# A change to a kernel

A Trainium2 kernel in Tile. Each change is traced through the code before it is run; then its result is given, and at the end why.

## The inputs

From the reference program:

~~~python
D_MODEL = 1024
BATCH = 1
SEQ = 512
DEPTH = 1
DEC_BATCH = 1
DEC_SEQ = 1024
PAST_LEN = 128
HEAD_DIM = 64
ATTN_HEADS = 8
ATTN_WIDTH = ATTN_HEADS * HEAD_DIM
DILATION_PATTERNS = ((128, 1), (512, 4), (2048, 16))
ATTN_BLOCK = 64
ROPE_THETA = 10000.0
GLA_HEADS = 4
GLA_DK = 64
GLA_DV = 128
GLA_KW = GLA_HEADS * GLA_DK
GLA_VW = GLA_HEADS * GLA_DV
GLA_GATE_RANK = 16
GLA_TAU = 16.0
GLA_CHUNK = 64
MIX_WIDTH = ATTN_WIDTH + GLA_VW
D_FF = -(-8 * D_MODEL // (3 * 256)) * 256
EPS = 1e-6
MASK_VALUE = -1e30
SPLIT_SIZES = (ATTN_WIDTH, ATTN_WIDTH, ATTN_WIDTH, GLA_KW, GLA_KW, GLA_VW, GLA_VW, GLA_GATE_RANK, GLA_GATE_RANK)
IN_COLS = sum(SPLIT_SIZES)
kernel_name = "hybrid_dilated_attn_gla_encoder"
_drawn_inputs = setup_inputs
def setup_inputs(seed: int = 0) -> dict:
    key = jax.random.key(seed)
    ks = jax.random.split(key, 16)
    f32 = jnp.float32
    nrm = lambda k, shape, scale: jax.random.normal(k, shape, f32) * scale
    return {
        "x_prompt": nrm(ks[0], (BATCH, SEQ, D_MODEL), 1.0),
        "x_sample": nrm(ks[1], (DEC_BATCH, DEC_SEQ, D_MODEL), 1.0),
        "norm1_g": 1.0 + nrm(ks[2], (DEPTH, D_MODEL), 0.02),
        "w_in": nrm(ks[3], (DEPTH, D_MODEL, IN_COLS), D_MODEL ** -0.5),
        "gate_up_fwd": nrm(ks[4], (DEPTH, GLA_GATE_RANK, GLA_KW), GLA_GATE_RANK ** -0.5),
        "gate_bias_fwd": nrm(ks[5], (DEPTH, GLA_KW), 0.1),
        "gate_up_bwd": nrm(ks[6], (DEPTH, GLA_GATE_RANK, GLA_KW), GLA_GATE_RANK ** -0.5),
        "gate_bias_bwd": nrm(ks[7], (DEPTH, GLA_KW), 0.1),
        "gla_norm_g": 1.0 + nrm(ks[8], (DEPTH, GLA_VW), 0.02),
        "w_out": nrm(ks[9], (DEPTH, MIX_WIDTH, D_MODEL), MIX_WIDTH ** -0.5),
        "norm2_g": 1.0 + nrm(ks[10], (DEPTH, D_MODEL), 0.02),
        "w_gate": nrm(ks[11], (DEPTH, D_MODEL, D_FF), D_MODEL ** -0.5),
        "w_up": nrm(ks[12], (DEPTH, D_MODEL, D_FF), D_MODEL ** -0.5),
        "w_down": nrm(ks[13], (DEPTH, D_FF, D_MODEL), D_FF ** -0.5),
        "final_norm_g": 1.0 + nrm(ks[14], (D_MODEL,), 0.02),
    }
def setup_inputs(seed=0):
    import zlib
    import numpy as np
    out = dict(_drawn_inputs(seed))
    spreads = {}
    factors = {'norm1_g': 3.055,
     'gate_bias_fwd': 3.949,
     'gate_bias_bwd': 4.168,
     'gla_norm_g': 6.898,
     'norm2_g': 4.208,
     'final_norm_g': 2.873}
    for name, (base, spread) in spreads.items():
        noise = np.random.default_rng([zlib.crc32(name.encode()), seed]).standard_normal(out[name].shape)
        drawn = base * np.exp(spread * noise) if base else spread * noise
        out[name] = jnp.asarray(drawn.astype(out[name].dtype))
    for name, factor in factors.items():
        out[name] = (out[name] * factor).astype(out[name].dtype)
    return out
~~~

## The kernel

This version passes the check below.

~~~python
from contextlib import ExitStack
import numpy as np
import concourse.bass as bass
import concourse.tile as tile
from concourse import mybir
from concourse._compat import with_exitstack
F32 = mybir.dt.float32
F32R = mybir.dt.float32r
BF16 = mybir.dt.bfloat16
U32 = mybir.dt.uint32
AF = mybir.ActivationFunctionType
ALU = mybir.AluOpType
AX = mybir.AxisListType
PSUM = bass.MemoryType.PSUM
DRAM = bass.MemoryType.DRAM
P = 128
D = 1024
KD = D // P
FF = 2816
NF = FF // P
EPS = 1e-6
NEG = -1e30
ROT = 64
class Seq:
    def __init__(self, name, S, rot, x, y, rope, mask):
        self.name, self.S, self.rot, self.x, self.y = name, S, rot, x, y
        self.T = S // P
        self.rope_src, self.mask_src = rope, mask
    def rows(self, j):
        t = j * P - self.rot
        if t >= 0:
            return [(0, t, P)]
        return [(0, t + self.S, -t), (-t, 0, P + t)]
@with_exitstack
def tile_trunk(ctx: ExitStack, tc: tile.TileContext, a: dict):
    nc = tc.nc
    seqs = [
        Seq("a", 512, 0, a["x_prompt"], a["y_prompt"], a["c_rope_a"], a["c_mask_a"]),
        Seq("b", 1024, ROT, a["x_sample"], a["y_sample"], a["c_rope_b"], a["c_mask_b"]),
    ]
    dram = ctx.enter_context(tc.tile_pool(name="dram", bufs=1, space=DRAM))
    x2d = [dram.tile([s.S, D], F32, name=f"x2d_{s.name}") for s in seqs]
    cst = ctx.enter_context(tc.tile_pool(name="cst", bufs=1))
    ident = cst.tile([P, P], F32, name="ident")
    nc.sync.dma_start(out=ident, in_=a["c_ident"])
    nhalf = cst.tile([P, 2], F32, name="nhalf")
    nc.vector.memset(nhalf, -0.5)
    def rms_rstd(pool, ss, n, width, nm):
        ms = pool.tile([P, n], F32, tag="ms", name=f"ms_{nm}")
        nc.vector.tensor_scalar(out=ms, in0=ss, scalar1=1.0 / width, scalar2=EPS, op0=ALU.mult, op1=ALU.add)
        rs = pool.tile([P, n], F32, tag="rs", name=f"rs_{nm}")
        nc.gpsimd.tensor_tensor(out=rs, in0=ms, in1=nhalf[:, 0:n], op=ALU.pow)
        return rs
    def split(h, l, src):
        nc.scalar.copy(out=h, in_=src)
        nc.vector.tensor_tensor(out=l, in0=src, in1=h.bitcast(F32), op=ALU.subtract)
    def split_scaled(h, l, src, g):
        nc.scalar.mul(out=h, in_=src, mul=g)
        nc.vector.scalar_tensor_tensor(
            out=l, in0=src, scalar=g, in1=h.bitcast(F32), op0=ALU.mult, op1=ALU.subtract
        )
    def mm3(out, xs, ws, n=KD):
        for k in range(n):
            (xh, xl), (wh, wl) = xs(k), ws(k)
            nc.tensor.matmul(out, xh, wh, start=(k == 0), stop=False)
            nc.tensor.matmul(out, xh, wl, start=False, stop=False)
            nc.tensor.matmul(out, xl, wh, start=False, stop=(k == n - 1))
    def merge(x, y):
        n, m = len(x), len(y)
        if not n or not m:
            return x + y
        out, b = [], 0
        for a in range(n):
            out.append(x[a])
            while b < m and (b + 1) * n <= (a + 1) * m:
                out.append(y[b])
                b += 1
        return out + y[b:]
    with ExitStack() as m:
        E = m.enter_context
        cm = E(tc.tile_pool(name="cm", bufs=1))
        w_p = E(tc.tile_pool(name="w", bufs=16))
        u_p = E(tc.tile_pool(name="u", bufs=11))
        s_p = E(tc.tile_pool(name="sp", bufs=14))
        hn_p = E(tc.tile_pool(name="hn", bufs=16))
        t_p = E(tc.tile_pool(name="tp", bufs=3))
        acc_p = E(tc.tile_pool(name="acc", bufs=2, space=PSUM))
        sc_p = E(tc.tile_pool(name="sc", bufs=3, space=PSUM))
        tr_p = E(tc.tile_pool(name="tr", bufs=2, space=PSUM))
        pv_p = E(tc.tile_pool(name="pv", bufs=1, space=PSUM))
        mixd = [dram.tile([KD, P, s.S], F32, name=f"mixd_{s.name}") for s in seqs]
        vd = dram.tile([4, 1024, P], F32, name="vd")
        lsed = dram.tile([4, 2, 2, 2, 512], F32, name="lsed")
        w_in = a["w_in"][0]
        nc.scalar.preload_act_table_set("natural_log_exp_and_others")
        g1 = cm.tile([P, KD], F32, name="g1")
        nc.sync.dma_start(out=g1, in_=a["norm1_g"][0].rearrange("(k p) -> p k", p=P))
        hn = {"a": {}, "b": {}}
        def norm_tile(s, j):
            xs = []
            ss = t_p.tile([P, 2], F32, tag="ss", name="ss")
            junk = s_p.tile([P, D], BF16, tag="s", name="junk")
            for q in range(2):
                xt = s_p.tile([P, 512], F32, tag="s", name=f"x_{s.name}{j}")
                for p0, t0, n in s.rows(j):
                    nc.sync.dma_start(out=xt[p0:p0 + n], in_=s.x[0, t0:t0 + n, 512 * q:512 * q + 512])
                nc.scalar.activation(out=junk[:, 512 * q:512 * q + 512], in_=xt, func=AF.Square,
                                     accum_out=ss[:, q:q + 1])
                xs.append(xt)
            nc.vector.tensor_tensor(out=ss[:, 0:1], in0=ss[:, 0:1], in1=ss[:, 1:2], op=ALU.add)
            rs = rms_rstd(t_p, ss[:, 0:1], 1, D, f"n1{s.name}{j}")
            h = hn_p.tile([P, KD, P], F32R, tag="hn", name=f"hnh_{s.name}{j}")
            l = hn_p.tile([P, KD, P], F32R, tag="hn", name=f"hnl_{s.name}{j}")
            for q in range(2):
                nc.vector.tensor_scalar(out=xs[q], in0=xs[q], scalar1=rs, scalar2=None, op0=ALU.mult)
                tr = tr_p.tile([P, 4, P], F32, tag="tr", name="trn")
                for i in range(4):
                    nc.tensor.transpose(tr[:, i], xs[q][:, i * P:(i + 1) * P], ident)
                split(h[:, 4 * q:4 * q + 4], l[:, 4 * q:4 * q + 4], tr)
            hn[s.name][j] = (h, l)
        def norm_steps(s):
            return [lambda j=j: norm_tile(s, j) for j in range(s.T)]
        def load_w(nm, c0, stride, n, extra=None):
            w = []
            N = n * P + (32 if extra else 0)
            for k in range(KD):
                raw = s_p.tile([P, 512], F32, tag="s", name=f"wr_{nm}{k}")
                rows = w_in[k * P:(k + 1) * P]
                nc.sync.dma_start(
                    out=raw[:, 0:n * P].rearrange("p (t c) -> p t c", c=P),
                    in_=rows[:, c0:c0 + n * stride].rearrange("p (t c) -> p t c", c=stride)[:, :, 0:P],
                )
                if extra:
                    nc.sync.dma_start(out=raw[:, n * P:N], in_=rows[:, extra:extra + 32])
                wt = w_p.tile([P, 2, 384], F32R, tag="w", name=f"w_{nm}{k}")
                h, l = wt[:, 0, 0:N], wt[:, 1, 0:N]
                split_scaled(h, l, raw[:, 0:N], g1[:, k:k + 1])
                w.append((h, l))
            return w
        def proj(s, j, w, n):
            ps = acc_p.tile([P, 512], F32, tag="acc", name="acc")
            h, l = hn[s.name][j]
            mm3(ps[:, 0:n], lambda k: (h[:, k], l[:, k]), lambda k: w[k])
            return ps
        def attn_load(s, u):
            return load_w(f"at{s.name}{u}", u * P, 512, 3)
        class Attn:
            def __init__(self, si, s, u, rope, mask):
                self.si, self.s, self.u, self.rope, self.mask = si, s, u, rope, mask
            def proj_steps(self):
                return [lambda: setattr(self, "w", attn_load(self.s, self.u))] + [
                    lambda j=j: self.proj(j) for j in range(self.s.T)
                ] + [lambda: self.turn(self.s.T - 1), self.values]
            def proj(self, j):
                s, rope = self.s, self.rope
                nm = f"{s.name}{self.u}"
                if j == 0:
                    self.qh, self.ql, self.kh, self.kl = [
                        u_p.tile([P, s.S], F32R, tag="u", name=f"{x}_{nm}") for x in ("qh", "ql", "kh", "kl")
                    ]
                    self.vn = u_p.tile([P, s.T, P], F32, tag="u", name=f"vn_{nm}")
                ps = proj(s, j, self.w, 384)
                if j:
                    self.turn(j - 1)
                nc.scalar.copy(out=self.vn[:, j], in_=ps[:, 256:384])
                tab = s_p.tile([P, 2, 256], F32, tag="s", name="tab")
                ta, tb = tab[:, 0], tab[:, 1]
                cosb = rope[:, j, 0:32].unsqueeze(1).broadcast_to([P, 8, 32])
                nc.vector.tensor_tensor(
                    out=ta.rearrange("p (g c) -> p g c", c=32),
                    in0=ps[:, 0:256].rearrange("p (g c) -> p g c", c=32), in1=cosb, op=ALU.mult,
                )
                pv4 = ps[:, 0:256].rearrange("p (g h c) -> p g h c", h=2, c=32)
                tb4 = tb.rearrange("p (g h c) -> p g h c", h=2, c=32)
                for hf in range(2):
                    sinb = rope[:, j, 32 + 32 * hf:64 + 32 * hf].unsqueeze(1).broadcast_to([P, 4, 32])
                    nc.vector.tensor_tensor(out=tb4[:, :, hf], in0=pv4[:, :, 1 - hf], in1=sinb, op=ALU.mult)
                nc.vector.tensor_tensor(out=ta, in0=ta, in1=tb, op=ALU.add)
                self.ta = ta
            def turn(self, j):
                s, S = self.s, self.s.S
                ta = self.ta
                if j % 2 == 0:
                    self.tr = tr_p.tile([P, 2, 2, P], F32, tag="tr", name="trqk")
                tr = self.tr
                for c in range(2):
                    nc.tensor.transpose(tr[:, c, j % 2], ta[:, c * P:(c + 1) * P], ident)
                if j % 2 == 1:
                    c0 = (j - 1) * P
                    split(self.kh[:, c0:c0 + 256].rearrange("p (j c) -> p j c", j=2),
                          self.kl[:, c0:c0 + 256].rearrange("p (j c) -> p j c", j=2), tr[:, 1])
                    flat = tr[:, 0].rearrange("p j c -> p (j c)")
                    q0 = c0 - s.rot
                    qh, ql = self.qh, self.ql
                    if q0 < 0:
                        split(qh[:, S + q0:S], ql[:, S + q0:S], flat[:, 0:-q0])
                        split(qh[:, 0:256 + q0], ql[:, 0:256 + q0], flat[:, -q0:256])
                    else:
                        split(qh[:, q0:q0 + 256], ql[:, q0:q0 + 256], flat)
            def values(self):
                if not self.s.rot:
                    return
                u = self.u
                nc.sync.dma_start(out=vd[u].rearrange("(t p) d -> p t d", p=P), in_=self.vn)
                self.vm = u_p.tile([P, 2, 4, P], F32, tag="u", name=f"vm_{self.s.name}{u}")
                for kv in range(2):
                    nc.sync.dma_start(
                        out=self.vm[:, kv], in_=vd[u, 512 * kv:512 * kv + 512].rearrange("(p r) d -> p r d", r=4)
                    )
            def core_steps(self):
                s = self.s
                self.blk, self.sts = {}, {}
                if s.rot:
                    ids = [(hf, pat, bp) for hf in range(2) for pat in range(2) for bp in range(2)]
                else:
                    ids = [(0, 0, t) for t in range(s.T)]
                n = len(ids)
                steps = []
                for i in range(n + 2):
                    if i < n:
                        steps.append(lambda b=ids[i]: self.score(*b))
                    if 0 <= i - 1 < n:
                        steps.append(lambda b=ids[i - 1]: self.flip(*b))
                    if 0 <= i - 2:
                        steps.append(lambda b=ids[i - 2]: self.mixv(*b))
                return steps
            def qk(self, out, b, lhs, rhs):
                for n, (x, y) in enumerate(((self.qh, self.kh), (self.qh, self.kl), (self.ql, self.kh))):
                    nc.tensor.matmul(out, lhs(x[b:b + 64]), rhs(y[b:b + 64]), start=(n == 0), stop=(n == 2))
            def score(self, hf, pat, bp):
                s, T, mask = self.s, self.s.T, self.mask
                G = 2 if s.rot else 1
                W = 512 // G
                if not s.rot:
                    st = t_p.tile([P, 3, 1, 2, 1], F32, tag="st", name="st")
                elif pat == 0 and bp == 0:
                    st = t_p.tile([P, 4, 2, 2, 4], F32, tag="st", name="st")
                else:
                    st = self.st
                self.st = st
                self.sts[hf] = st
                MX, NM, DEN = range(3)
                i0 = 2 * bp if s.rot else 0
                sms = []
                for hd in range(2):
                    b = 64 * hd
                    sc = sc_p.tile([P, 512], F32, tag="sc", name="sc")
                    sm = s_p.tile([P, 512], F32, tag="s", name="sm")
                    for g in range(G):
                        cs = slice(g * W, (g + 1) * W)
                        if not s.rot:
                            t = bp
                            self.qk(sc, b, lambda q: q[:, t * P:(t + 1) * P], lambda k: k)
                            mk = mask[:, 384 - P * t:896 - P * t]
                        else:
                            i = i0 + g
                            t = 4 * hf + i
                            if pat == 0:
                                lq = lambda q: q[:, t * P:(t + 1) * P]
                                if t < T - 1:
                                    self.qk(sc[:, cs], b, lq, lambda k: k[:, t * P:t * P + 256])
                                else:
                                    self.qk(sc[:, g * W:g * W + P], b, lq, lambda k: k[:, t * P:t * P + P])
                                    self.qk(sc[:, g * W + P:g * W + W], b, lq, lambda k: k[:, 0:P])
                            else:
                                q0 = 512 * hf + i
                                self.qk(sc[:, cs], b, lambda q: q[:, q0:q0 + 509:4], lambda k: k[:, i::4])
                            mi = (0 if t == 0 else 2 if t == T - 1 else 1) if pat == 0 else 3 + hf
                            mk = mask[:, mi * 256:mi * 256 + 256]
                        nc.vector.tensor_tensor_reduce(
                            out=sm[:, cs], in0=sc[:, cs], in1=mk, scale=1.0, scalar=-3e38, op0=ALU.add, op1=ALU.max,
                            accum_out=st[:, MX, pat, hd, i0 + g:i0 + g + 1],
                        )
                    sl = slice(i0, i0 + G)
                    nc.vector.tensor_scalar(
                        out=st[:, NM, pat, hd, sl], in0=st[:, MX, pat, hd, sl], scalar1=-0.125, scalar2=None,
                        op0=ALU.mult,
                    )
                    for g in range(G):
                        cs = slice(g * W, (g + 1) * W)
                        nc.scalar.activation(
                            out=sm[:, cs], in_=sm[:, cs], func=AF.Exp, scale=0.125,
                            bias=st[:, NM, pat, hd, i0 + g:i0 + g + 1],
                            accum_out=st[:, DEN, pat, hd, i0 + g:i0 + g + 1],
                        )
                    rd = t_p.tile([P, G], F32, tag="rd", name="rd")
                    nc.vector.reciprocal(out=rd, in_=st[:, DEN, pat, hd, sl])
                    for g in range(G):
                        cs = slice(g * W, (g + 1) * W)
                        nc.vector.tensor_scalar(
                            out=sm[:, cs], in0=sm[:, cs], scalar1=rd[:, g:g + 1], scalar2=None, op0=ALU.mult
                        )
                    sms.append(sm)
                self.blk[hf, pat, bp] = sms
            def flip(self, hf, pat, bp):
                out = []
                for hd, sm in enumerate(self.blk[hf, pat, bp]):
                    tr = tr_p.tile([P, 4, P], F32, tag="tr", name="trp")
                    for i in range(4):
                        nc.tensor.transpose(tr[:, i], sm[:, i * P:(i + 1) * P], ident)
                    o = s_p.tile([P, 4, P], F32, tag="s", name="ptt")
                    if hd:
                        nc.vector.tensor_copy(out=o, in_=tr)
                    else:
                        nc.scalar.copy(out=o, in_=tr)
                    out.append(o)
                self.blk[hf, pat, bp] = out
            def mixv(self, hf, pat, bp):
                s, T = self.s, self.s.T
                ptt = self.blk.pop((hf, pat, bp))
                first, last = bp == 0, bp == (1 if s.rot else T - 1)
                if first:
                    self.pv = pv_p.tile([P, 512], F32, tag="pv", name="pv")
                for n in range(4):
                    for hd in range(2):
                        b = 64 * hd
                        if not s.rot:
                            i, v = bp, self.vn[:, n, b:b + 64]
                        else:
                            i, kv = 2 * bp + n // 2, n % 2
                            v = self.vn[:, (4 * hf + i + kv) % T, b:b + 64] if pat == 0 else self.vm[:, kv, i, b:b + 64]
                        nc.tensor.matmul(
                            self.pv[b:b + 64, i * P:(i + 1) * P], v, ptt[hd][:, n],
                            start=(first and n == 0), stop=(last and n == 3),
                        )
                if not last:
                    return
                o = s_p.tile([P, 512], F32, tag="s", name="oa")
                nc.scalar.copy(out=o, in_=self.pv)
                if not s.rot:
                    nc.sync.dma_start(out=mixd[self.si][self.u], in_=o)
                elif pat == 0:
                    self.o0 = o
                else:
                    self.unite(hf, self.o0, o)
            def unite(self, hf, o0, o1):
                u, st = self.u, self.sts[hf]
                MX, NM, DEN, LSE = range(4)
                nc.scalar.activation(out=st[:, LSE], in_=st[:, DEN], func=AF.Ln)
                nc.vector.tensor_tensor(out=st[:, LSE], in0=st[:, LSE], in1=st[:, NM], op=ALU.subtract)
                nc.sync.dma_start(out=lsed[u, hf, 1].rearrange("h (p r) -> p h r", r=4), in_=st[:, LSE, 1])
                tr = tr_p.tile([8, P], F32, tag="tr", name="trl")
                nc.tensor.transpose(tr, st[:, LSE, 0].rearrange("p h t -> p (h t)"), ident)
                lr = t_p.tile([8, P], F32, tag="lr", name="lr")
                nc.vector.tensor_copy(out=lr, in_=tr)
                nc.sync.dma_start(out=lsed[u, hf, 0].rearrange("h (t p) -> (h t) p", p=P), in_=lr)
                ws = []
                for pat in range(2):
                    wt = s_p.tile([P, 512], F32, tag="s", name="wt")
                    for hd in range(2):
                        nc.sync.dma_start(
                            out=wt[64 * hd:64 * hd + 64],
                            in_=lsed[u, hf, pat, hd:hd + 1].partition_broadcast(64).rearrange("p o c -> p (o c)"),
                        )
                    ws.append(wt)
                wt = ws[0]
                nc.vector.tensor_tensor(out=wt, in0=ws[1], in1=wt, op=ALU.subtract)
                nc.scalar.activation(out=wt, in_=wt, func=AF.Exp)
                nc.scalar.activation(out=wt, in_=wt, func=AF.Ln, bias=1.0)
                nc.scalar.activation(out=wt, in_=wt, func=AF.Exp, scale=-1.0)
                om = o1.rearrange("p (r c) -> p c r", r=4)
                ol = o0.rearrange("p (c r) -> p c r", r=4)
                nc.vector.tensor_tensor(out=ol, in0=ol, in1=om, op=ALU.subtract)
                nc.vector.tensor_tensor(out=o0, in0=o0, in1=wt, op=ALU.mult)
                nc.vector.tensor_tensor(out=ol, in0=ol, in1=om, op=ALU.add)
                nc.sync.dma_start(out=mixd[self.si][u, :, 512 * hf:512 * hf + 512], in_=o0)
        class Gla:
            def __init__(self, si, s, g, rt):
                self.si, self.s, self.g, self.rt = si, s, g, rt
                self.nm = f"{s.name}g{g}"
                self.N = 2 * s.T
                self.d = {}
            def chunk(self, j, c):
                return (2 * j + c - self.s.rot // 64) % self.N
            def state(self, n):
                return self.st[n // 4][:, n % 4]
            def dcol(self, n, h):
                return self.dec[:, (n + self.s.rot // 64) % self.N, h:h + 1]
            def load(self):
                g = self.g
                self.wv = load_w(f"v{self.nm}", 2048 + 256 * g, P, 2)
                self.wa = load_w(f"a{self.nm}", 1536 + P * g, 256, 2, extra=3072 if g == 0 else None)
            def load_og(self):
                self.wo = load_w(f"o{self.nm}", 2560 + 256 * self.g, P, 2)
            def begin(self):
                s, N, nm = self.s, self.N, self.nm
                four = lambda x, n: [u_p.tile([P, 4, 2, P], F32, tag="u", name=f"{x}_{nm}{i}") for i in range(n)]
                self.vt, self.qeT, self.am = [four(x, s.T // 4) for x in ("vt", "qe", "am")]
                self.st = four("st", N // 4)
                self.dec = t_p.tile([P, N, 2], F32, tag="dec", name=f"dec_{nm}", bufs=2)
                nc.gpsimd.memset(self.state(0)[0:64], 0.0)
                nc.gpsimd.memset(self.state(N - 1)[64:128], 0.0)
                for x in self.am:
                    nc.gpsimd.memset(x, 0.0)
            def sweep1(self):
                T = self.s.T
                out = [self.begin]
                for i in range(T + 4):
                    if i < T:
                        out.append(lambda i=i: self.v(i))
                    if 0 <= i - 3 < T:
                        out.append(lambda i=i: self.turn(i - 3))
                    if i < T:
                        out.append(lambda i=i: self.qk(i))
                    if i == T:
                        out.append(self.load_og)
                    if 0 <= i - 4 < T:
                        out.append(lambda i=i: self.local(i - 4))
                    if 0 <= i - 2 < T:
                        out.append(lambda i=i: self.decays(i - 2))
                    if 0 <= i - 1 < T:
                        out.append(lambda i=i: self.gates(i - 1))
                return out
            def sweep2(self):
                T = self.s.T
                order = list(range(T - 1, -1, -1))
                out = []
                for i in range(T + 2):
                    if i < T:
                        out.append(lambda i=i: self.og(order[i]))
                    if 0 <= i - 1 < T:
                        out.append(lambda i=i: self.out(order[i - 1]))
                    if 0 <= i - 2 < T:
                        out.append(lambda i=i: self.store(order[i - 2]))
                return out
            def pair(self, x, dt=F32):
                t = s_p.tile([P, 2, 256], dt, tag="s", name=f"{x}_{self.nm}")
                return t[:, 0], t[:, 1]
            def v(self, j):
                ps = proj(self.s, j, self.wv, 256)
                nc.scalar.copy(out=self.vt[j // 4][:, j % 4], in_=ps[:, 0:256].rearrange("p (h c) -> p h c", h=2))
            def qk(self, j):
                g = self.g
                ps = proj(self.s, j, self.wa, 288 if g == 0 else 256)
                t = s_p.tile([P, 512], F32, tag="s", name=f"qk_{self.nm}")
                qk = t[:, 0:256]
                nc.scalar.copy(out=qk, in_=ps[:, 0:256])
                if g == 0:
                    rs = t_p.tile([P, 96], F32R, tag="rsp", name=f"rs_{self.nm}")
                    nc.scalar.copy(out=rs.rearrange("p (b c) -> p b c", c=32)[:, 0::2],
                                   in_=ps[:, 256:288].unsqueeze(1).broadcast_to([P, 2, 32]))
                    nc.vector.tensor_tensor(out=rs[:, 32:64], in0=ps[:, 256:288], in1=rs[:, 0:32].bitcast(F32), op=ALU.subtract)
                    self.d[j] = {"qk": qk, "rs": rs.bitcast(F32)}
                else:
                    self.d[j] = {"qk": qk}
            def gates(self, j):
                g, rt, d = self.g, self.rt, self.d[j]
                if g == 0:
                    tr = tr_p.tile([P, P], F32, tag="tr", name="trr")
                    nc.tensor.transpose(tr[0:96], d["rs"], ident)
                    nc.scalar.copy(out=rt[:, j * P:(j + 1) * P], in_=tr[0:96])
                zp = tr_p.tile([P, 256], F32, tag="tr", name="zp")
                nc.tensor.matmul(zp, rt[:, j * P:(j + 1) * P], ub[:, g].rearrange("p h d e -> p (h d e)"),
                                 start=True, stop=True)
                z, e = self.pair("ze")
                nc.vector.tensor_tensor(out=z, in0=zp, in1=bb[:, g].rearrange("p h d e -> p (h d e)"), op=ALU.add)
                nc.scalar.activation(out=e, in_=z, func=AF.Abs)
                nc.scalar.activation(out=e, in_=e, func=AF.Exp, scale=-1.0)
                nc.scalar.activation(out=e, in_=e, func=AF.Ln, bias=1.0)
                nc.vector.scalar_tensor_tensor(out=z, in0=z, scalar=0.0, in1=e, op0=ALU.min, op1=ALU.subtract)
                d["la"] = z
                d["lhl"] = self.pair("lhl", F32R)
                split(d["lhl"][0], d["lhl"][1], z)
            def decays(self, j):
                d = self.d[j]
                la, (lh, ll), qk = d["la"], d["lhl"], d["qk"]
                cp = tr_p.tile([P, 512], F32, tag="tr", name="cp")
                for mi in range(2):
                    cs = slice(256 * mi, 256 * mi + 256)
                    nc.tensor.matmul(cp[:, cs], tri[:, 1 - mi], lh, start=True, stop=False)
                    nc.tensor.matmul(cp[:, cs], tri[:, 1 - mi], ll, start=False, stop=True)
                dp = tr_p.tile([P, 2, 2], F32, tag="tr", name="dp")
                for h in range(2):
                    nc.tensor.matmul(dp[:, :, h], la[:, h * P:(h + 1) * P], chs, start=(h == 0), stop=(h == 1))
                v4 = lambda t: t.rearrange("p (h d e) -> p h d e", h=2, d=2)
                vd4 = lambda t: v4(t).rearrange("p h d e -> p d h e")
                e1, e2 = self.pair("e12")
                e3, d["kT"] = self.pair("e3k")
                csel = cp[:, 64:448].rearrange("p (d y e) -> p d y e", d=2, y=3)[:, ::-1, 0::2]
                nc.scalar.activation(out=vd4(e1), in_=csel, func=AF.Exp, scale=1.0 / 16)
                nc.scalar.activation(out=vd4(e2), in_=csel, func=AF.Exp, scale=-1.0 / 16)
                for k in range(2):
                    nc.vector.tensor_tensor(
                        out=v4(e3)[:, :, k], in0=v4(cp[:, 256 * k:256 * k + 256])[:, :, k], in1=v4(la)[:, :, k],
                        op=ALU.subtract,
                    )
                nc.scalar.activation(out=e3, in_=e3, func=AF.Exp, scale=1.0 / 16)
                nc.scalar.activation(out=self.dec[:, 2 * j:2 * j + 2], in_=dp, func=AF.Exp, scale=1.0 / 16)
                qb, kb = [qk[:, o:o + P].rearrange("p (h e) -> p h e", h=2).unsqueeze(2).broadcast_to([P, 2, 2, 64])
                          for o in (0, P)]
                nc.vector.tensor_tensor(out=v4(e1), in0=v4(e1), in1=qb, op=ALU.mult)
                nc.vector.tensor_tensor(out=v4(e2), in0=v4(e2), in1=kb, op=ALU.mult)
                nc.gpsimd.tensor_tensor(out=v4(e3), in0=v4(e3), in1=kb, op=ALU.mult)
                d["e"] = (e1, e2, e3)
            def turn(self, j):
                d = self.d[j]
                tr = tr_p.tile([P, 2, 2, P], F32, tag="tr", name="trg")
                for i in range(2):
                    for h in range(2):
                        nc.tensor.transpose(tr[:, i, h], d["e"][i][:, h * P:(h + 1) * P], ident)
                nc.scalar.mul(out=self.qeT[j // 4][:, j % 4], in_=tr[:, 0], mul=0.125)
                nc.vector.tensor_copy(out=d["kT"].rearrange("p (h c) -> p h c", h=2), in_=tr[:, 1])
            def local(self, j):
                N = self.N
                d = self.d.pop(j)
                kT = d["kT"].rearrange("p (h c) -> p h c", h=2)
                qT, A, v, e3 = self.qeT[j // 4][:, j % 4], self.am[j // 4][:, j % 4], self.vt[j // 4][:, j % 4], d["e"][2]
                for k in range(2):
                    b = 64 * k
                    ap = sc_p.tile([P, 2, P], F32, tag="sc", name="ap")
                    for h in range(2):
                        nc.tensor.matmul(ap[:, h], kT[b:b + 64, h], qT[b:b + 64, h], start=True, stop=True)
                    nc.vector.copy_predicated(
                        out=A, mask=trim[:, k].bitcast(U32).unsqueeze(1).broadcast_to([P, 2, P]), data=ap
                    )
                for c in range(2):
                    n = self.chunk(j, c)
                    b = 64 * c
                    kv = sc_p.tile([P, 2, P], F32, tag="sc", name="kv")
                    for h in range(2):
                        nc.tensor.matmul(kv[:, h], e3[b:b + 64, h * P:(h + 1) * P], v[b:b + 64, h], start=True, stop=True)
                    if n + 1 < N:
                        for h in range(2):
                            nc.vector.scalar_tensor_tensor(
                                out=self.state(n + 1)[0:64, h], in0=self.state(n)[0:64, h],
                                scalar=self.dcol(n, h)[0:64], in1=kv[0:64, h], op0=ALU.mult, op1=ALU.add,
                            )
                    if n > 0:
                        nc.scalar.copy(out=self.state(n - 1)[64:128], in_=kv[64:128])
            def back(self, n):
                for h in range(2):
                    nc.vector.scalar_tensor_tensor(
                        out=self.state(n - 1)[64:128, h], in0=self.state(n)[64:128, h],
                        scalar=self.dcol(n, h)[64:128], in1=self.state(n - 1)[64:128, h], op0=ALU.mult, op1=ALU.add,
                    )
            def og(self, j):
                ps = proj(self.s, j, self.wo, 256)
                sg, sx = self.pair("sg")
                nc.scalar.activation(out=sg, in_=ps[:, 0:256], func=AF.Exp, scale=-1.0)
                nc.scalar.activation(out=sg, in_=sg, func=AF.Ln, bias=1.0)
                nc.scalar.activation(out=sg, in_=sg, func=AF.Exp, scale=-1.0)
                nc.vector.tensor_tensor(out=sg, in0=sg, in1=ps[:, 0:256], op=ALU.mult)
                self.d[j] = (sg, sx)
            def out(self, j):
                if not hasattr(self, "done"):
                    self.done = self.N - 1
                low = min(self.chunk(j, 0), self.chunk(j, 1))
                while self.done > low:
                    self.back(self.done)
                    self.done -= 1
                sg, sx = self.d[j]
                jj = j % 4
                op = pv_p.tile([P, 2, P], F32, tag="pv", name="op")
                for h in range(2):
                    nc.tensor.matmul(op[:, h], self.am[j // 4][:, jj, h], self.vt[j // 4][:, jj, h],
                                     start=(h == 0), stop=False)
                for h in range(2):
                    for c in range(2):
                        nc.tensor.matmul(
                            op[64 * c:64 * c + 64, h], self.qeT[j // 4][:, jj, h, 64 * c:64 * c + 64],
                            self.state(self.chunk(j, c))[:, h], start=False, stop=(h == 1),
                        )
                ss = t_p.tile([P, 2], F32, tag="ss", name="ss")
                for h in range(2):
                    nc.scalar.activation(out=sx[:, h * P:(h + 1) * P], in_=op[:, h], func=AF.Square,
                                         accum_out=ss[:, h:h + 1])
                rs = rms_rstd(t_p, ss, 2, P, f"{self.nm}{j}")
                for h in range(2):
                    nc.vector.scalar_tensor_tensor(
                        out=sg[:, h * P:(h + 1) * P], in0=op[:, h], scalar=rs[:, h:h + 1],
                        in1=sg[:, h * P:(h + 1) * P], op0=ALU.mult, op1=ALU.mult,
                    )
            def store(self, j):
                s, g = self.s, self.g
                sg, sx = self.d.pop(j)
                tr = tr_p.tile([P, 2, P], F32, tag="tr", name="tro")
                for h in range(2):
                    nc.tensor.transpose(tr[:, h], sg[:, h * P:(h + 1) * P], ident)
                ot = sx.rearrange("p (k c) -> p k c", k=2)
                nc.scalar.copy(out=ot, in_=tr)
                for p0, t0, n in s.rows(j):
                    nc.sync.dma_start(
                        out=mixd[self.si][4 + 2 * g:6 + 2 * g, :, t0:t0 + n].rearrange("k p c -> p k c"),
                        in_=ot[:, :, p0:p0 + n],
                    )
        wo = []
        def wout_step(k):
            h = hn_p.tile([P, D], F32R, tag="hn", name=f"woh{k}")
            l = hn_p.tile([P, D], F32R, tag="hn", name=f"wol{k}")
            for c in range(2):
                cs = slice(512 * c, 512 * c + 512)
                raw = s_p.tile([P, 512], F32, tag="s", name=f"wor{k}{c}")
                nc.sync.dma_start(out=raw, in_=a["w_out"][0, k * P:(k + 1) * P, cs])
                if k < 4:
                    split(h[:, cs], l[:, cs], raw)
                else:
                    split_scaled(h[:, cs], l[:, cs], raw, gg[:, k - 4:k - 3])
            wo.append((h, l))
        def out_tile(si, s, j):
            h = u_p.tile([P, KD, P], F32R, tag="u", name=f"mh_{s.name}{j}")
            lr = u_p.tile([P, KD, P], F32R, tag="u", name=f"ml_{s.name}{j}")
            l = u_p.tile([P, KD, P], F32, tag="u", name=f"mr_{s.name}{j}")
            nc.sync.dma_start(out=l, in_=mixd[si][:, :, j * P:(j + 1) * P].rearrange("k p c -> p k c"))
            split(h, lr, l)
            for c in range(2):
                cs = slice(512 * c, 512 * c + 512)
                xt = s_p.tile([P, 512], F32, tag="s", name=f"xr_{s.name}{j}{c}")
                nc.sync.dma_start(out=xt, in_=s.x[0, j * P:(j + 1) * P, cs])
                ps = acc_p.tile([P, 512], F32, tag="acc", name="acco")
                mm3(ps, lambda k: (h[:, k], lr[:, k]), lambda k: (wo[k][0][:, cs], wo[k][1][:, cs]))
                nc.vector.tensor_tensor(out=xt, in0=ps, in1=xt, op=ALU.add)
                nc.sync.dma_start(out=x2d[si][j * P:(j + 1) * P, cs], in_=xt)
        def constants():
            nonlocal tri, trim, chs, gg, ub, bb
            tri = cm.tile([P, 2, P], F32R, name="tri")
            trim = cm.tile([P, 2, P], F32, name="trim")
            nc.sync.dma_start(out=trim, in_=a["c_trimask"])
            trif = s_p.tile([P, 2, P], F32, tag="s", name="trif")
            nc.sync.dma_start(out=trif, in_=a["c_tri"])
            nc.scalar.copy(out=tri, in_=trif)
            chs = cm.tile([P, 2], F32, name="chs")
            nc.sync.dma_start(out=chs, in_=a["c_chunk"])
            gg = cm.tile([P, 4], F32, name="gg")
            nc.sync.dma_start(out=gg, in_=a["gla_norm_g"][0].rearrange("(h p) -> p h", p=P))
            ub = cm.tile([96, 2, 2, 2, 64], F32R, name="ub")
            ubr = s_p.tile([P, 2, 2, 2, 64], F32, tag="s", name="ubr")
            nc.gpsimd.memset(ubr, 0.0)
            for rep in range(3):
                for d, nm in enumerate(("fwd", "bwd")):
                    nc.sync.dma_start(
                        out=ubr[32 * rep + 16 * d:32 * rep + 16 * d + 16, :, :, d, :],
                        in_=a[f"gate_up_{nm}"][0].rearrange("r (g h e) -> r g h e", g=2, h=2),
                    )
            nc.scalar.copy(out=ub[0:96], in_=ubr[0:96])
            nc.vector.tensor_tensor(
                out=ub[64:96], in0=ubr[64:96], in1=ub[64:96].bitcast(F32), op=ALU.subtract
            )
            bb = cm.tile([P, 2, 2, 2, 64], F32, name="bb")
            for d, nm in enumerate(("fwd", "bwd")):
                nc.sync.dma_start(
                    out=bb[:, :, :, d, :].rearrange("p g h e -> p (g h) e"),
                    in_=a[f"gate_bias_{nm}"].partition_broadcast(P).rearrange("p o (g e) -> p (o g) e", e=64),
                )
        tri = trim = chs = gg = ub = bb = None
        tabs = {}
        def tables(s):
            rope = cm.tile([P, s.T, 96], F32, tag="rope", name=f"rope_{s.name}")
            nc.sync.dma_start(out=rope, in_=s.rope_src)
            mask = cm.tile([P, s.mask_src.shape[1]], F32, tag="mask", name=f"mask_{s.name}")
            nc.sync.dma_start(out=mask, in_=s.mask_src)
            tabs[s.name] = (rope, mask)
        sa, sb = seqs
        rts = {s.name: cm.tile([96, s.S], F32R, tag="rt", name=f"rt_{s.name}") for s in seqs}
        glas = {(s.name, g): Gla(si, s, g, rts[s.name]) for si, s in enumerate(seqs) for g in range(2)}
        attns = {(s.name, u): Attn(si, s, u, None, None) for si, s in enumerate(seqs) for u in range(4)}
        def set_tables(s):
            tables(s)
            for u in range(4):
                attns[s.name, u].rope, attns[s.name, u].mask = tabs[s.name]
        steps = []
        norm_tile(sa, 0)
        glas["a", 0].load()
        for j in range(1, sa.T):
            norm_tile(sa, j)
        constants()
        set_tables(sa)
        steps += glas["a", 0].sweep1()
        for si, s in enumerate(seqs):
            g0, g1_ = glas[s.name, 0], glas[s.name, 1]
            at = [attns[s.name, u] for u in range(4)]
            steps += merge(g0.sweep2(), [g1_.load])
            steps += g1_.sweep1()
            steps += merge(g1_.sweep2(), at[0].proj_steps())
            for u in range(3):
                nxt = at[u + 1].proj_steps()
                if si == 0 and u == 2:
                    nxt += norm_steps(sb)[0:4]
                steps += merge(at[u].core_steps(), nxt)
            last = at[3].core_steps()
            if si == 0:
                steps += merge(last, norm_steps(sb)[4:] + [lambda: set_tables(sb), glas["b", 0].load])
                steps += glas["b", 0].sweep1()
            else:
                fill = [lambda k=k: wout_step(k) for k in range(KD)]
                fill += [lambda j=j: out_tile(0, sa, j) for j in range(sa.T)]
                steps += merge(last, fill)
        steps += [lambda j=j: out_tile(1, sb, j) for j in range(sb.T)]
        for f in steps:
            f()
    with ExitStack() as m:
        E = m.enter_context
        hb_p = E(tc.tile_pool(name="hb", bufs=1))
        cf = E(tc.tile_pool(name="cf", bufs=1))
        ac_p = E(tc.tile_pool(name="ac", bufs=12))
        g_p = E(tc.tile_pool(name="g", bufs=2))
        wr_p = E(tc.tile_pool(name="wr", bufs=3))
        wh_p = E(tc.tile_pool(name="wh", bufs=4))
        wd_p = E(tc.tile_pool(name="wd", bufs=2))
        e_p = E(tc.tile_pool(name="e", bufs=3))
        t_p = E(tc.tile_pool(name="tf", bufs=3))
        gu_p = E(tc.tile_pool(name="gu", bufs=4, space=PSUM))
        dn_p = E(tc.tile_pool(name="dn", bufs=2, space=PSUM))
        tr_p = E(tc.tile_pool(name="trf", bufs=2, space=PSUM))
        g2 = cf.tile([P, D], F32, name="g2")
        nc.sync.dma_start(out=g2, in_=a["norm2_g"].partition_broadcast(P).rearrange("p o d -> p (o d)"))
        fg = cf.tile([P, D], F32, name="fg")
        nc.sync.dma_start(out=fg, in_=a["final_norm_g"].partition_broadcast(P))
        tiles = [(si, j) for si, s in enumerate(seqs) for j in range(s.T)]
        NT = 6
        H = NT * P // 2
        def norm2(blk):
            bt = tiles[blk * NT:(blk + 1) * NT]
            hb = hb_p.tile([P, KD, NT * P], F32R, tag="h", name=f"hbh{blk}")
            lb = hb_p.tile([P, KD, NT * P], F32R, tag="l", name=f"hbl{blk}")
            acc = []
            for i, (si, j) in enumerate(bt):
                xt = ac_p.tile([P, D], F32, tag="ac", name=f"xa{blk}{i}")
                nc.sync.dma_start(out=xt, in_=x2d[si][j * P:(j + 1) * P, :])
                acc.append(xt)
                hx = e_p.tile([P, D], F32, tag="hx", name="hx", bufs=2)
                ss = t_p.tile([P, 1], F32, tag="ss", name="ss")
                nc.scalar.activation(out=hx, in_=xt, func=AF.Square, accum_out=ss)
                rs = rms_rstd(t_p, ss, 1, D, f"n2{blk}{i}")
                nc.vector.scalar_tensor_tensor(out=hx, in0=xt, scalar=rs, in1=g2, op0=ALU.mult, op1=ALU.mult)
                for q in range(2):
                    tr = tr_p.tile([P, 4, P], F32, tag="tr", name="trf")
                    for n in range(4):
                        k = 4 * q + n
                        nc.tensor.transpose(tr[:, n], hx[:, k * P:(k + 1) * P], ident)
                    cs = slice(i * P, (i + 1) * P)
                    split(hb[:, 4 * q:4 * q + 4, cs], lb[:, 4 * q:4 * q + 4, cs], tr)
            return bt, hb, lb, acc
        def load_gu(blk, f):
            out = []
            for wn in ("w_gate", "w_up"):
                wr = wh_p.tile([P, 2, KD, P], F32R, tag="wh", name=f"h{wn}{blk}{f}")
                wt = wr_p.tile([P, KD, P], F32, tag="wr", name=f"r{wn}{blk}{f}")
                nc.sync.dma_start(
                    out=wt, in_=a[wn][0, :, f * P:(f + 1) * P].rearrange("(k p) c -> p k c", p=P)
                )
                split(wr[:, 0], wr[:, 1], wt)
                out.append(wr)
            return out
        def gate_up(blk, grp, hb, lb):
            gt = g_p.tile([P, 2, 2, NT * P], F32R, tag="g", name=f"g{blk}_{grp}")
            for n in range(2):
                f = 2 * grp + n
                ps = {}
                for wi, wt in enumerate(load_gu(blk, f)):
                    for hf in range(2):
                        ps[wi, hf] = gu_p.tile([P, H], F32, tag="gu", name="gu")
                    for k in range(KD):
                        for part, src in ((0, hb), (0, lb), (1, hb)):
                            for hf in range(2):
                                nc.tensor.matmul(
                                    ps[wi, hf], wt[:, part, k], src[:, k, hf * H:(hf + 1) * H],
                                    start=(k == 0 and part == 0 and src is hb),
                                    stop=(k == KD - 1 and part == 1),
                                )
                for hf in range(2):
                    e = e_p.tile([P, H], F32, tag="e", name="e")
                    nc.scalar.activation(out=e, in_=ps[0, hf], func=AF.Silu)
                    nc.vector.tensor_tensor(out=e, in0=e, in1=ps[1, hf], op=ALU.mult)
                    cs = slice(hf * H, (hf + 1) * H)
                    split(gt[:, n, 0, cs], gt[:, n, 1, cs], e)
            return gt
        def down(blk, grp, gt, acc, bt):
            wd = []
            for n in range(2):
                f = 2 * grp + n
                wr = wd_p.tile([P, 2, D], F32R, tag="wd", name=f"wd{blk}{f}")
                wt = wr_p.tile([P, D], F32, tag="wr", name=f"rd{blk}{f}")
                nc.sync.dma_start(out=wt, in_=a["w_down"][0, f * P:(f + 1) * P, :])
                split(wr[:, 0], wr[:, 1], wt)
                wd.append(wr)
            for i, (si, j) in enumerate(bt):
                ts = slice(i * P, (i + 1) * P)
                for c in range(2):
                    cs = slice(512 * c, 512 * c + 512)
                    ps = dn_p.tile([P, 512], F32, tag="dn", name="dn")
                    mm3(ps, lambda n: (gt[:, n, 0, ts], gt[:, n, 1, ts]),
                        lambda n: (wd[n][:, 0, cs], wd[n][:, 1, cs]), n=2)
                    nc.vector.tensor_tensor(out=acc[i][:, cs], in0=ps, in1=acc[i][:, cs], op=ALU.add)
                if grp == NF // 2 - 1:
                    hx = e_p.tile([P, D], F32, tag="hx", name="hy", bufs=2)
                    ss = t_p.tile([P, 1], F32, tag="ss", name="ss")
                    nc.scalar.activation(out=hx, in_=acc[i], func=AF.Square, accum_out=ss)
                    rs = rms_rstd(t_p, ss, 1, D, f"nf{blk}{i}")
                    nc.vector.scalar_tensor_tensor(out=hx, in0=acc[i], scalar=rs, in1=fg, op0=ALU.mult, op1=ALU.mult)
                    nc.sync.dma_start(out=seqs[si].y[0, j * P:(j + 1) * P, :], in_=hx)
        nxt = norm2(0)
        for blk in range(2):
            bt, hb, lb, acc = nxt
            prev = None
            for grp in range(NF // 2):
                gt = gate_up(blk, grp, hb, lb)
                if grp == NF // 2 - 1 and blk == 0:
                    nxt = norm2(1)
                if prev is not None:
                    down(blk, *prev, acc, bt)
                prev = (grp, gt)
            down(blk, *prev, acc, bt)
def _rope(tokens):
    inv = (np.float32(10000.0) ** (-np.arange(0, 64, 2, dtype=np.float32) / np.float32(64))).astype(np.float32)
    ang = tokens.astype(np.float32)[:, None] * inv[None, :]
    c, s = np.cos(ang), np.sin(ang)
    t = np.concatenate([c, -s, s], axis=1).astype(np.float32)
    return np.ascontiguousarray(t.reshape(-1, P, 96).transpose(1, 0, 2))
def _logmult(count):
    t = np.full(count.shape, NEG, np.float64)
    t[count > 0] = 8.0 * np.log(count[count > 0])
    return t.astype(np.float32)
def _constants():
    c = {"c_ident": np.eye(P, dtype=np.float32)}
    c["c_rope_a"] = _rope(np.arange(512))
    c["c_rope_b"] = _rope((np.arange(1024) - ROT) % 1024)
    p = np.arange(P)[:, None]
    near = lambda d: sum(((np.abs(d) <= 64 * r) & (d % r == 0)).astype(int) for r in (1, 4, 16))
    c["c_mask_a"] = _logmult(near(np.arange(896)[None, :] - 384 - p))
    m = np.arange(256)[None, :] - 64 - p
    band = (np.abs(m) <= 64).astype(int)
    key = np.arange(256)[None, :]
    i_key = (key - 16) % 256
    masks = [band * (key >= 64), band, band * (key < 192)]
    for hf in range(2):
        d = i_key - (128 * hf + p)
        masks.append((np.abs(d) <= 64).astype(int) + (d % 4 == 0))
    c["c_mask_b"] = _logmult(np.concatenate(masks, axis=1))
    s, t = np.arange(P)[:, None], np.arange(P)[None, :]
    same = (s // 64) == (t // 64)
    c["c_tri"] = np.stack([same & (s <= t), same & (s >= t)], axis=1).astype(np.float32)
    c["c_trimask"] = np.stack([same & (s <= t), same & (s > t)], axis=1).astype(np.float32)
    c["c_chunk"] = (s // 64 == np.arange(2)[None, :]).astype(np.float32)
    return c
_INS = ["x_prompt", "x_sample", "norm1_g", "w_in", "gate_up_fwd", "gate_bias_fwd", "gate_up_bwd", "gate_bias_bwd",
        "gla_norm_g", "w_out", "norm2_g", "w_gate", "w_up", "w_down", "final_norm_g"]
_OUTS = {"y_prompt": (1, 512, 1024), "y_sample": (1, 1024, 1024)}
def kernel(**inputs):
    import concourse.bacc as _bacc
    from concourse.bass_utils import run_bass_kernel_spmd as _run
    nc = _bacc.Bacc("TRN2", target_bir_lowering=False, num_devices=1)
    arrays = {n: np.ascontiguousarray(inputs[n]) for n in _INS}
    arrays.update(_constants())
    aps = {n: nc.dram_tensor(n, v.shape, mybir.dt.from_np(v.dtype), kind="ExternalInput").ap() for n, v in arrays.items()}
    for n, shape in _OUTS.items():
        aps[n] = nc.dram_tensor(n, shape, F32, kind="ExternalOutput").ap()
    with tile.TileContext(nc) as tc:
        tile_trunk(tc, aps)
    r = _run(nc, [arrays], core_ids=[0])
    return r.results[0]["y_prompt"], r.results[0]["y_sample"]
~~~

## The check

Each version is built for the chip and then run in the instruction-level simulator with its race detector on. The run must end, and the outputs must be finite and agree with the reference within bounds. A version can fail by a data race, a semaphore race, a deadlock, NaN or inf, wrong values, a read of memory that it has not written, or a refusal by the build. The simulator fills memory that was never written with NaN and refuses most reads of bytes that still belong to an earlier tile. Tile gives a tile its slot at its first write; tiles of one tag take their slots in the order in which the code first writes them, while other ready work may be reordered; a deadlock over slots is found when the kernel is built. The race detector takes semaphore waits and drains, with what follows from them, as order. Queue order serves between TensorE's matmuls and transposes, except in the row-tile case below; on another engine it does not order a compute instruction's write after an earlier compute instruction's read, whatever the distance. It also counts as data races, when nothing orders them, two engines on one PSUM bank and 32-partition quadrant, reads included; two matmuls from different row tiles of one tiling mode into one bank and quadrant; and two Pool instructions in which different Q7 cores both read or both write the same 16 partitions, the cores being counted from each operand's start partition. A wait on an engine's compute instruction covers its earlier compute instructions. Most reads of SBUF or PSUM bytes last written under another tensor's name are refused, padding included.

## Change 1, to the kernel above

~~~diff
--- before.py
+++ after.py
@@ -21,6 +21,7 @@
 EPS = 1e-6
 NEG = -1e30
 ROT = 64
+PAR = {"s": 13, "u": 10, "w": 16, "rw": 4}
 class Seq:
     def __init__(self, name, S, rot, x, y, rope, mask):
         self.name, self.S, self.rot, self.x, self.y = name, S, rot, x, y
@@ -79,9 +80,10 @@
     with ExitStack() as m:
         E = m.enter_context
         cm = E(tc.tile_pool(name="cm", bufs=1))
-        w_p = E(tc.tile_pool(name="w", bufs=16))
-        u_p = E(tc.tile_pool(name="u", bufs=11))
-        s_p = E(tc.tile_pool(name="sp", bufs=14))
+        w_p = E(tc.tile_pool(name="w", bufs=PAR["w"]))
+        u_p = E(tc.tile_pool(name="u", bufs=PAR["u"]))
+        s_p = E(tc.tile_pool(name="sp", bufs=PAR["s"]))
+        rw_p = E(tc.tile_pool(name="rw", bufs=PAR["rw"]))
         hn_p = E(tc.tile_pool(name="hn", bufs=16))
         t_p = E(tc.tile_pool(name="tp", bufs=3))
         acc_p = E(tc.tile_pool(name="acc", bufs=2, space=PSUM))
@@ -124,7 +126,7 @@
             w = []
             N = n * P + (32 if extra else 0)
             for k in range(KD):
-                raw = s_p.tile([P, 512], F32, tag="s", name=f"wr_{nm}{k}")
+                raw = rw_p.tile([P, 384], F32, tag="rw", name=f"wr_{nm}{k}")
                 rows = w_in[k * P:(k + 1) * P]
                 nc.sync.dma_start(
                     out=raw[:, 0:n * P].rearrange("p (t c) -> p t c", c=P),
~~~

### Trace

1. The hunks, in order.
- `PAR` is a new dictionary of buffer counts.
- The pools: `w` stays at 16 slots, `u` goes from 11 to 10, `sp` from 14 to 13, and a new SBUF pool `rw` has 4 slots.
- `load_w`: `raw` moves from `s_p` tag `s`, `[P, 512]`, to `rw_p` tag `rw`, `[P, 384]`.

2. Does it fit? A `u` slot is at most 1024 fp32 = 4096 bytes and an `s` slot is 2048. The cut frees 4096 + 2048 = 6144. `rw` takes 4 * 384 * 4 = 6144. The growth is 0 bytes.

3. Does `raw` overflow? `N` is 384 for `n=3`, and 256 or 288 for `n=2`. `raw[:, 0:N]` stays within 384, and the DMAs write all of it first: `0:n*P`, then `n*P:N` with `extra`. Slots rotate after `split_scaled` reads them, and its outputs are in `w`. This closes.

4. Sequence a with 10 `u` slots. `Gla.begin` needs 1+1+1+2 = 5. An `Attn` without `rot` needs `vn, kh, kl, qh, ql` = 5, because `values` returns at once. Two overlapping sets make 10, which fits.

5. Sequence b, GLA: `vt`, `qe`, `am` take 2 each and `st` takes 4, so 10. In `merge(g1_.sweep2(), at[0].proj_steps())`, `vn` must now wait for a release. Can `out(4)` still run? `proj(0)` and `og(4)` hold both `acc` slots until `vn` is written, but the matmuls of `out(4)` need no new `acc` or `s` slot. After them `vt[1]`, `qe[1]`, `am[1]` and `st[2]` are free, enough for `vn, kh, kl, qh`. `ql` waits for `st[1]`, freed after `out(2)`. The stores may stall on `tr`, but `og(2)` and `out(2)` take none. No cycle is shown here.

6. Sequence b, attention u=0 against u=1. `values` adds `vm`, so the running unit holds 6: `qh, ql, kh, kl, vn, vm`. The next unit first writes `vn` in `proj(0)`, then in `turn(1)` `kh, kl, qh, ql`. 6 + 5 = 11, and the pool has 10: after `vn, kh, kl, qh`, `ql` has no slot. With 11 it had one, and only the final `vm` waited.

7. What would release a slot? The current q and k live until the last score, s7; `vn` until the last `pat == 0` mix, m5; `vm` until m7. Can the core reach any of these while `ql` waits?

8. The order in `merge`: the core has 24 steps (s0, s1, f0, s2, f1, m0, s3, f2, m1, s4, f3, m2, s5, f4, ...; f is `flip`). The next unit has 11. Step b goes in when `(b + 1) * n <= (a + 1) * m`. `proj(2)`, the fourth, which calls `turn(1)`, follows 9 core steps (4*24/11 = 8.7). `proj(3)`, the fifth, follows 11 (10.9), just after f3. It calls `turn(2)`.

9. The `tr` tag has 2 slots. `trqk` of tiles 0 and 1 is read by `split(qh[:, 0:256 + q0], ql[:, 0:256 + q0], ...)`, whose subtraction writes `ql`. While `ql` has no slot that `tr` slot stays held. The `trp` tiles of f3 pass one by one through the other. Then `trqk` of tiles 2 and 3 takes it: its transposes need only `ta`, and its own `ql` split waits too. Both slots are now held.

10. Could f4 go first? Its `trp` follows that `trqk` in the tag's write order, so no. Could scores alone reach s7? s5 may run, but `ptt` of f4 precedes `sm` of s6 in tag `s`, and `ptt` is a copy from the blocked `trp`. So s6 and s7 do not run. m5 needs f5 and m7 needs f7. No member of the 6 is released.

11. Is another `u` slot free at that point? Every GLA tile has been released, but the 10 slots hold exactly the 6 current tiles plus `vn, kh, kl, qh`. The cycle is closed: `ql` waits for the core to end, the core waits for `tr`, and `tr` waits for `ql`.

12. `sp` at 13: the raw weight loads of `load_w` have left the tag, which lightens it. No separate fault is needed there.

13. Weighing: space and `raw` close. The one fault is the `u` count against sequence b's overlapping attention units, which follows from the tag orders on any schedule. No data comes out wrong first; the build should find a deadlock over slots.

Verdict before the run: it deadlocks (chance of passing: 4 in 100).

### Result

The version deadlocked.

~~~text
DeadlockException: Deadlock detected!
Tile w_atb30_8670 (needed by I-8671, InstActivation from kernel.py::59) is waiting for a slot of tag 'w' of pool 'w' (bufs=16); all of that tag's slots are held by w_atb10_6976, w_atb11_6981, w_atb12_6986, w_atb13_6991, w_atb14_6996, w_atb15_7001, w_atb16_7006, w_atb17_7011, w_atb20_7823, w_atb21_7828, w_atb22_7833, w_atb23_7838, w_atb24_7843, w_atb25_7848, w_atb26_7853, w_atb27_7858.
Tile wr_atb34_8688 (needed by I-8689, InstDMACopy from kernel.py::131) is waiting for a slot of tag 'rw' of pool 'rw' (bufs=4); all of that tag's slots are held by wr_atb30_8668, wr_atb31_8673, wr_atb32_8678, wr_atb33_8683.
Tile ql_b1_7063 (needed by I-7229, InstTensorTensor from kernel.py::57) is waiting for a slot of tag 'u' of pool 'u' (bufs=10); all of that tag's slots are held by kh_b0_6289, kh_b1_7064, kl_b0_6290, kl_b1_7065, qh_b0_6287, qh_b1_7062, ql_b0_6288, vm_b0_6888, vn_b0_6291, vn_b1_7066.
Tile trp_7370 (needed by I-7371, InstMatmult from kernel.py::302) is waiting for a slot of tag 'tr' of pool 'tr' (bufs=2); all of that tag's slots are held by trqk_7166, trqk_7312.
Tile acc_7544 (needed by I-7545, InstMatmult from kernel.py::66) is waiting for a slot of tag 'acc' (without tag= or offset=, a tile's tag is its name) of pool 'acc' (bufs=2); all of that tag's slots are held by acc_7384, acc_7487.
Tile sc_7598 (needed by I-7600, InstMatmult from kernel.py::231) is waiting for a slot of tag 'sc' (without tag= or offset=, a tile's tag is its name) of pool 'sc' (bufs=3); all of that tag's slots are held by sc_7453, sc_7470, sc_7581.
If the tiles on a line above must be live at the same time, raise bufs= for their tag or give some of them another tag.
  line 849, in kernel: with tile.TileContext(nc) as tc:
~~~

## Trying a fix

Steps 6 to 11 found it: ten `u` slots hold six `b0` tiles and four `b1` tiles, so `ql_b1` waits, `trqk_7166` and `trqk_7312` fill `tr`, and `trp_7370` waits. Eleven slots are needed; two `rw` slots and one `lr` slot balance the bytes.

~~~diff
--- before.py
+++ after.py
@@ -22,5 +22,5 @@
 NEG = -1e30
 ROT = 64
-PAR = {"s": 13, "u": 10, "w": 16, "rw": 4}
+PAR = {"s": 13, "u": 11, "w": 16, "rw": 2}
 class Seq:
     def __init__(self, name, S, rot, x, y, rope, mask):
@@ -344,5 +344,5 @@
                 tr = tr_p.tile([8, P], F32, tag="tr", name="trl")
                 nc.tensor.transpose(tr, st[:, LSE, 0].rearrange("p h t -> p (h t)"), ident)
-                lr = t_p.tile([8, P], F32, tag="lr", name="lr")
+                lr = t_p.tile([8, P], F32, tag="lr", name="lr", bufs=1)
                 nc.vector.tensor_copy(out=lr, in_=tr)
                 nc.sync.dma_start(out=lsed[u, hf, 0].rearrange("h (t p) -> (h t) p", p=P), in_=lr)
~~~

The eleventh `u` slot admits `ql_b1`; only the final `vm` then waits, without holding `tr`. It adds 4096 bytes, which two `rw` slots (3072) and two `lr` slots (1024) give back, so the total equals that of the passing kernel. A raw tile is freed by its split and `lr` by its store, so neither smaller count should close a cycle. The remaining risk is `sp` at 13, though the weight loads of `load_w` have left it. Chance of passing: 90 in 100.

The patched version passed the check.

The pass confirms that `u` at 11 ends the deadlock with `sp` at 13, `rw` at 2 and `lr` at 1; the version was not run on a chip. It cures the fault. Given up are the cut of `u`, two of the four raw weight buffers and the overlap of successive `lr` tiles. No run tested the `rw` and `lr` cuts alone, so neither is proven necessary.

## Why change 1 failed

The check's text decides the case: a slot is given at a tile's first write, and the tiles of one tag are first written in code order. A tile waiting for its slot therefore also pins whatever its pending write still has to read. Before the change the eleventh `u` slot protected `turn`: each `split` out of `trqk` could finish, and only `values`, which holds no `tr` slot, had to wait.

On a chip. The build stops while the instructions are being ordered, so no program exists and nothing reaches a chip.

The trace in hindsight. The forecast was right, by the real cause. Step 6 decided it, and steps 8 to 10 gave the `tr` half of the cycle. Step 10 is false in one detail, that s6 and s7 do not run: the held `sc_7453`, `sc_7470` and `sc_7581` were created after `trp_7370` of f4, so they are both heads of s6 and the first head of s7, and matmuls have written them. What cannot run is the rest of those scores, since their `sm` tiles come after `ptt` of f4 in tag `s`; the second head of s7 waits for `sc_7598`, so q and k of b0 are still not released. Recounted, these hold: the space in step 2, sequence a's 10 in step 4, sequence b's GLA count of 10 in step 5, and the 24 core and 11 projection steps with quotients 8.7 and 10.9 in step 8.

The message settles step 5's open doubt: the holders are attention tiles of b0 and b1, so the GLA handover to b0 got through even with ten slots. Step 12 holds too: `s` is not among the waiting tags, and the patched version passes with `sp` at 13.

To carry over. When a change lowers `bufs` of a tag shared by overlapping units, count the running unit's live tiles plus those the next unit first writes before the running one ends, and check whether a blocked write pins a slot the running unit needs.
